# A change to a kernel

A Trainium2 kernel in Tile for eight cores. Each change is traced through the code before it is run; then its result is given, and at the end why.

## The inputs

From the reference program:

~~~python
D_MODEL = 1024
BATCH = 1
SEQ = 256
DEPTH = 1
HEAD_DIM = 64
N_HEADS = D_MODEL // HEAD_DIM
N_HEADS_MOBA = N_HEADS // 2
N_HEADS_DIL = N_HEADS - N_HEADS_MOBA
MOBA_BLOCK = 256
MOBA_TOPK = 3
Q_BLOCK = 128
DILATED_BRANCHES = ((128, 1), (512, 4), (2048, 16))
D_FF = ((8 * D_MODEL // 3 + 255) // 256) * 256
ROPE_THETA = 10000.0
RMS_EPS = 1e-6
NEG_INF = -1e30
ATTN_SCALE = 1.0 / math.sqrt(HEAD_DIM)
kernel_name = "hybrid_moba_dilated_parallel_heads"
_drawn_inputs = setup_float32
def setup_float32(seed: int = 0) -> dict:
    key = jax.random.key(0)
    ks = jax.random.split(key, 12)
    f32 = jnp.float32
    x = jax.random.normal(ks[0], (BATCH, SEQ, D_MODEL), f32)
    attn_norm = 1.0 + 0.02 * jax.random.normal(ks[1], (D_MODEL,), f32)
    w_in = jax.random.normal(ks[2], (D_MODEL, 3 * D_MODEL), f32) * D_MODEL ** -0.5
    moba_out_norm = 1.0 + 0.02 * jax.random.normal(ks[3], (N_HEADS_MOBA * HEAD_DIM,), f32)
    dil_out_norm = 1.0 + 0.02 * jax.random.normal(ks[4], (N_HEADS_DIL * HEAD_DIM,), f32)
    w_out = jax.random.normal(ks[5], (D_MODEL, D_MODEL), f32) * D_MODEL ** -0.5
    ffn_norm = 1.0 + 0.02 * jax.random.normal(ks[6], (D_MODEL,), f32)
    w_gate = jax.random.normal(ks[7], (D_MODEL, D_FF), f32) * D_MODEL ** -0.5
    w_up = jax.random.normal(ks[8], (D_MODEL, D_FF), f32) * D_MODEL ** -0.5
    w_down = jax.random.normal(ks[9], (D_FF, D_MODEL), f32) * D_FF ** -0.5
    final_norm = 1.0 + 0.02 * jax.random.normal(ks[10], (D_MODEL,), f32)
    return {"x": x, "attn_norm": attn_norm, "w_in": w_in,
            "moba_out_norm": moba_out_norm, "dil_out_norm": dil_out_norm,
            "w_out": w_out, "ffn_norm": ffn_norm, "w_gate": w_gate,
            "w_up": w_up, "w_down": w_down, "final_norm": final_norm}
def setup_float32(seed=0):
    import zlib
    import numpy as np
    out = dict(_drawn_inputs(seed))
    spreads = {}
    factors = {'moba_out_norm': 5.565, 'dil_out_norm': 5.325, 'ffn_norm': 4.907, 'final_norm': 2.935}
    for name, (base, spread) in spreads.items():
        noise = np.random.default_rng([zlib.crc32(name.encode()), seed]).standard_normal(out[name].shape)
        drawn = base * np.exp(spread * noise) if base else spread * noise
        out[name] = __import__('jax').numpy.asarray(drawn.astype(out[name].dtype))
    for name, factor in factors.items():
        out[name] = (out[name] * factor).astype(out[name].dtype)
    return out
def setup_inputs():
    return {k: jnp.asarray(v).astype(jnp.bfloat16) for k, v in setup_float32(0).items()}
~~~

## The kernel

This version passes the check below.

~~~python
import math
import numpy as np
import ml_dtypes
import concourse.bass as bass
import concourse.tile as tile
from concourse import mybir
BF = mybir.dt.bfloat16
F32 = mybir.dt.float32
ALU = mybir.AluOpType
ACTF = mybir.ActivationFunctionType
AX = mybir.AxisListType
ENG = mybir.EngineType
CORES = ("core_a", "core_b", "hbm")
EPS = 1e-6
def input_shard_spec():
    return {
        "w_out": (None, CORES),
        "w_gate": (None, CORES),
        "w_up": (None, CORES),
        "w_down": (CORES, None),
        "moba_out_norm": (("core_b", "hbm"),),
        "dil_out_norm": (("core_b", "hbm"),),
        "ffn_norm": (CORES,),
        "final_norm": (CORES,),
    }
def _rope_table():
    inv = (np.float32(10000.0) ** (-np.arange(0, 64, 2, dtype=np.float32) / np.float32(64))).astype(np.float32)
    ang = inv[:, None] * np.arange(256, dtype=np.float32)[None, :]
    cos, sin = np.cos(ang), np.sin(ang)
    c = np.concatenate([cos, cos, cos, cos], axis=0)
    s = np.concatenate([sin, -sin, sin, -sin], axis=0)
    t = np.stack([c, s], axis=1).reshape(128, 2, 2, 128).transpose(2, 0, 1, 3)
    return np.ascontiguousarray(t.reshape(2, 128, 256)).astype(ml_dtypes.bfloat16)
def _perms():
    ident = np.eye(128)
    e = np.arange(128)
    perm = np.zeros((128, 128))
    perm[e ^ 32, e] = 1.0
    return np.concatenate([ident, perm], axis=1).astype(ml_dtypes.bfloat16)
def _masks():
    q = np.arange(256)[:, None]
    k = np.arange(256)[None, :]
    rel = q - k
    causal = rel >= 0
    moba = np.where(causal, 0.0, -1e30)
    w = (causal & (rel <= 128)).astype(np.float64) + (causal & (rel % 4 == 0)) + (causal & (rel % 16 == 0))
    dil = np.where(w > 0, np.log(np.maximum(w, 1.0)), -1e30)
    both = []
    for i, m in enumerate((moba, dil)):
        m = m[128:]
        hi = m.astype(ml_dtypes.bfloat16)
        lo = np.where(m < -1.0, 0.0, m - hi.astype(np.float64)).astype(ml_dtypes.bfloat16)
        sel = np.zeros((128, 2))
        sel[:, i] = 1.0
        both.append(np.concatenate([hi, lo, sel.astype(ml_dtypes.bfloat16)], axis=1))
    return np.stack([both[0]] * 4 + [both[1]] * 4)
def kernel(tc, ins, outs):
    nc = tc.nc
    V, S, T, G = nc.vector, nc.scalar, nc.tensor, nc.gpsimd
    x, w_in = ins["x"], ins["w_in"]
    out = outs[0]
    rope_d = nc.inline_tensor(_rope_table(), name="rope_table")
    perm_d = nc.inline_tensor(_perms(), name="perm_table")
    mask_d = nc.inline_tensor(_masks(), name="mask_table")
    with tc.sbuf_pool(name="sb", bufs=1) as sb, tc.psum_pool(name="ps", bufs=8) as psp:
        def st(shape, dt, name):
            return sb.tile(shape, dt, name=name, tag=name)
        def pt(shape, dt, name):
            return psp.tile(shape, dt, name=name, tag="ps")
        allO = [st([128, 8, 128], BF, f"allO{b}") for b in range(2)]
        allS = [st([128, 8, 2], F32, f"allS{b}") for b in range(2)]
        allX = [st([128, 8, 128], BF, f"allX{b}") for b in range(2)]
        allXs = [st([128, 9, 1], F32, f"allXs{b}") for b in range(2)]
        allY = [st([128, 2, 8, 64], BF, f"allY{b}") for b in range(2)]
        allZ = [st([128, 2, 8, 64], BF, f"allZ{b}") for b in range(2)]
        allZs = [st([128, 9, 2], F32, f"allZs{b}") for b in range(2)]
        shared = [t[:] for t in allO + allX] + [t[:, :, 0:1] for t in allS] + [t[:, 0:8, :] for t in allXs + allZs]
        shared += [t[:, k] for t in allY + allZ for k in range(2)]
        with tc.manual_schedule(engines={ENG.PE, ENG.Activation, ENG.DVE, ENG.Pool, ENG.SP}), \
                tc.collective(replica_groups=[list(range(8))], shared_outs=shared, sems=18) as cc:
            cst = st([128, 2, 128], BF, "cst")
            pid = nc.sync.partition_id()
            x0 = st([128, 1024], BF, "x0")
            x1 = st([128, 1024], BF, "x1")
            xt = [x0, x1]
            S.dma_start(out=x0[:], in_=x[0, 0:128, :])
            avec = st([8, 128], BF, "avec")
            S.dma_start(out=avec[:], in_=ins["attn_norm"][:].rearrange("(c p) -> c p", p=128))
            S.dma_start(out=cst[:].rearrange("p a n -> p (a n)"), in_=perm_d[:, :])
            rope = [st([128, 2, 128], BF, f"rope{b}") for b in range(2)]
            ident, perm = cst[:, 0, :], cst[:, 1, :]
            zz = st([128, 128], BF, "zz")
            V.memset(zz[:], 0.0)
            def warm(n):
                dps = pt([128, 512], F32, "dps")
                for _ in range(n):
                    T.matmul(dps[:], lhsT=zz[:], rhs=zz[:].unsqueeze(1).to_broadcast([128, 4, 128]), start=True, stop=True)
            dmy = st([128, 1], F32, "dmy")
            S.activation(dmy[:], zz[:, 0:1], ACTF.Exp)
            ones = st([128, 128], BF, "ones")
            V.memset(ones[:], 1.0)
            nhalf = st([128, 2], F32, "nhalf")
            G.memset(nhalf[:], -0.5)
            permP = st([128, 2, 2, 128], BF, "permP")
            V.memset(permP[:], 0.0)
            vx = [st([128, 2, 192], BF, f"vx{b}") for b in range(2)]
            act = [st([128, 3, 128], BF, f"act{b}") for b in range(2)]
            wd = st([128, 3, 1024], BF, "wd")
            for b in range(2):
                G.memset(vx[b][:], 0.0)
                G.memset(act[b][:, 2, 96:128], 0.0)
                G.memset(allXs[b][:, 8:9, :], EPS)
                G.memset(allS[b][:, :, 1:2], EPS / 4)
                G.memset(allZs[b][:, 8:9, :], EPS / 2)
            win = st([128, 8, 3, 128], BF, "win")
            win_v = w_in[:, :].rearrange("(c p) (t n) -> p c t n", p=128, t=3)
            for c in range(0, 8, 4):
                for t in range(2):
                    nc.sync.dma_start(out=win[:, c:c + 4, t, :], in_=win_v[:, c:c + 4, t, bass.ds(pid * 128, 128)])
                if c == 0:
                    nc.sync.dma_start(out=rope[0][:].rearrange("p a n -> p (a n)"), in_=rope_d[0, :, :])
            nc.sync.dma_start(out=x1[:], in_=x[0, 128:256, :])
            mtab = st([128, 514], BF, "mtab")
            nc.sync.dma_start(out=mtab[:], in_=mask_d[bass.ds(pid, 1), :, :].rearrange("a p n -> p (a n)"))
            nc.sync.dma_start(out=win[:, :, 2, :], in_=win_v[:, :, 2, bass.ds(pid * 128, 128)])
            nc.sync.dma_start(out=rope[1][:].rearrange("p a n -> p (a n)"), in_=rope_d[1, :, :])
            ovec = st([3, 128], BF, "ovec")
            nc.sync.dma_start(out=ovec[0:1, :], in_=ins["moba_out_norm"][:].unsqueeze(0))
            nc.sync.dma_start(out=ovec[1:2, :], in_=ins["dil_out_norm"][:].unsqueeze(0))
            nc.sync.dma_start(out=ovec[2:3, :], in_=ins["ffn_norm"][:].unsqueeze(0))
            wout = st([128, 8, 128], BF, "wout")
            nc.sync.dma_start(out=wout[:], in_=ins["w_out"][:, :].rearrange("(c p) n -> p c n", p=128))
            xown = st([128, 2, 128], BF, "xown")
            nc.sync.dma_start(out=xown[:], in_=x[0, :, bass.ds(pid * 128, 128)].rearrange("(b p) n -> p b n", p=128))
            gfin = st([128, 128], BF, "gfin")
            wgu = st([128, 8, 2, 352], BF, "wgu")
            G.memset(wd[96:128, 2, :], 0.0)
            def load_gu(pieces):
                for c, t in pieces:
                    if True:
                        nm = ("w_gate", "w_up")[t]
                        nc.sync.dma_start(out=wgu[:, c:c + 2, t, :], in_=ins[nm][c * 128:(c + 2) * 128, :].rearrange("(c p) n -> p c n", p=128))
            def load_wd0():
                nc.sync.dma_start(out=wd[:, 0, :], in_=ins["w_down"][0:128, :])
            def load_wd1():
                nc.sync.dma_start(out=wd[:, 1, :], in_=ins["w_down"][128:256, :])
                nc.sync.dma_start(out=wd[0:96, 2, :], in_=ins["w_down"][256:352, :])
                nc.sync.dma_start(out=gfin[:], in_=ins["final_norm"][:].unsqueeze(0).to_broadcast([128, 128]))
            warm(6)
            gaps = pt([128, 8], BF, "gaps")
            T.transpose(gaps[:], avec[:], ident[0:8, 0:8])
            gA = st([128, 8], F32, "gA")
            V.tensor_copy(gA[:], gaps[:])
            kT = st([128, 256], BF, "kT")
            inc = {}
            def bc(k, dst, src, **kw):
                inc[k] = cc.remote_dma_broadcast_einops(dst, src, remote_sem=cc.sems[k], **kw)
            def wait(k, dst):
                cc.wait_inc(cc.sems[k], inc[k], acquire=[dst])
            AG = dict(repeat="R p f -> S p R f")
            gO = st([128, 1], F32, "gO")
            gF = st([128, 1], F32, "gF")
            def misc():
                ops = pt([128, 3], BF, "ops")
                T.transpose(ops[:], ovec[:], ident[0:3, 0:3])
                gt = st([128, 2], F32, "gt")
                yield "ops"
                V.tensor_tensor(gt[:], ops[:, 0:2], mtab[:, 512:514], ALU.mult)
                yield "gt"
                V.tensor_tensor(gO[:], gt[:, 0:1], gt[:, 1:2], ALU.add)
                yield "gO"
                V.tensor_copy(gF[:], ops[:, 2:3])
                yield "gF"
            x2b = [st([128, 128], BF, f"x2b{b}") for b in range(2)]
            x2l = [st([128, 128], BF, f"x2l{b}") for b in range(2)]
            def front(b):
                n = 128 * (b + 1)
                nd = 5 + b
                xpd = pt([128, nd, 128], BF, f"xpd{b}")
                xpa = pt([128, 8 - nd, 128], BF, f"xpa{b}")
                for c in range(8):
                    T.transpose(xpd[:, c, :] if c < nd else xpa[:, c - nd, :], xt[b][:, c * 128:(c + 1) * 128], ident)
                junk = st([128, 1024], BF, f"junk{b}")
                ss = [st([128, 1], F32, f"ssx{b}{i}") for i in range(2)]
                ce = st([128, 1], F32, f"ce{b}")
                r1 = st([128, 1], F32, f"r1{b}")
                xT = st([128, 8, 128], BF, f"xT{b}")
                hs = (512, 640)[b]
                def evd(lo, hi):
                    V.tensor_tensor(xT[:, lo:hi, :], xpd[:, lo:hi, :], gA[:, lo:hi].unsqueeze(2).to_broadcast([128, hi - lo, 128]), ALU.mult)
                def eva(c):
                    S.activation(xT[:, c, :], xpa[:, c - nd, :], ACTF.Identity, scale=gA[:, c:c + 1])
                def rpow():
                    V.scalar_tensor_tensor(ce[:], ss[0][:], EPS, ss[1][:], op0=ALU.add, op1=ALU.add)
                    G.tensor_tensor(r1[:], ce[:], nhalf[:, 0:1], ALU.pow)
                S.activation(junk[:, 0:hs], xt[b][:, 0:hs], ACTF.Square, scale=1.0 / 32, accum_out=ss[0][:])
                V.scalar_tensor_tensor(junk[:, hs:1024], xt[b][:, hs:1024], 1.0 / 1024, xt[b][:, hs:1024], op0=ALU.mult, op1=ALU.mult, accum_out=ss[1][:])
                yield "xt"
                if b == 0:
                    evd(0, 2)
                    rpow()
                    evd(2, nd)
                    for c in range(nd, 8):
                        eva(c)
                    for m in range(2):
                        for h in range(2):
                            V.tensor_copy(permP[:, m, h, h * 64:h * 64 + 64], cst[:, m, h * 64:h * 64 + 64])
                else:
                    evd(0, 3)
                    eva(6)
                    yield "xa"
                    rpow()
                    yield "r1"
                    evd(3, 6)
                    eva(7)
                yield "x"
                dr = st([128, 128], BF, f"dr{b}")
                cs = st([128, 2, 128], BF, f"cs{b}")
                qk = pt([128, 2, 128], F32, f"qk{b}") if b else None
                qkb = None if b else [pt([128, 128], F32, f"qk{b}{t}") for t in range(2)]
                rB = pt([128, 128], F32, f"rB{b}")
                def qkt(t):
                    return qk[:, t, :] if b else qkb[t][:]
                def rot():
                    T.matmul(rB[:], lhsT=ones[:], rhs=dr[:], start=True, stop=True)
                    V.tensor_tensor(cs[:], rB[:].unsqueeze(1).to_broadcast([128, 2, 128]), rope[b][:], ALU.mult)
                V.tensor_scalar(dr[:], ident, r1[:], None, op0=ALU.mult)
                if b == 1:
                    yield "dr"
                for i, (c4, t) in enumerate(((0, 0), (0, 1), (4, 0), (4, 1))):
                    if b == 1 and i > 0:
                        yield f"qk{i}"
                    for c in range(c4, c4 + 4):
                        T.matmul(qkt(t), lhsT=win[:, c, t, :], rhs=xT[:, c, :], start=(c == 0 and (i == 0 or b == 0)), stop=(c == 7 and (i == 3 or b == 0)))
                    if b == 0 and i == 1:
                        rot()
                    if b == 0 and i < 3:
                        warm(1)
                yield "qk"
                if b == 1:
                    rot()
                    yield "cs"
                u = st([128, 2, 128], BF, f"u{b}")
                w = st([128, 2, 128], BF, f"w{b}")
                if b == 0:
                    for t in range(2):
                        V.tensor_tensor(u[:, t, :], qkt(t), cs[:, 0, :], ALU.mult)
                        V.tensor_tensor(w[:, t, :], qkt(t), cs[:, 1, :], ALU.mult)
                else:
                    V.tensor_tensor(u[:], qk[:], cs[:, 0, :].unsqueeze(1).to_broadcast([128, 2, 128]), ALU.mult)
                    yield "u"
                    V.tensor_tensor(w[:], qk[:], cs[:, 1, :].unsqueeze(1).to_broadcast([128, 2, 128]), ALU.mult)
                yield "w"
                rpk = pt([128, 128], F32, f"rpk{b}")
                rpq = pt([128, 2, 128], F32, f"rpq{b}")
                for i, (uu, m) in enumerate(((u, 0), (w, 1))):
                    for h in range(2):
                        T.matmul(rpq[:, h, :], lhsT=permP[:, m, h, :], rhs=uu[:, 0, :], start=(i == 0 and h == 0), stop=(i == 1 and h == 1))
                    if b == 1:
                        T.matmul(rpk[:], lhsT=cst[:, m, :], rhs=uu[:, 1, :], start=(i == 0), stop=(i == 1))
                if b == 0:
                    for i, (uu, m) in enumerate(((u, 0), (w, 1))):
                        T.matmul(rpk[:], lhsT=cst[:, m, :], rhs=uu[:, 1, :], start=(i == 0), stop=(i == 1))
                yield "rp"
                qp = st([128, 2, 128], BF, f"qp{b}")
                S.activation(qp[:], rpq[:], ACTF.Identity, scale=0.125)
                V.tensor_copy(kT[:, b * 128:(b + 1) * 128], rpk[:])
                yield "rope"
                sp = [pt([128, n], F32, f"s{b}{h}") for h in range(2)]
                mo = 256 - n
                for h in range(2):
                    for i in range(2):
                        T.matmul(sp[h][:], lhsT=ident, rhs=mtab[:, i * 256 + mo:i * 256 + 256], start=(i == 0), stop=False)
                yield "mask"
                for h in range(2):
                    T.matmul(sp[h][:], lhsT=qp[:, h, :], rhs=kT[:, 0:n], start=False, stop=True)
                yield "Smm"
                negm = [st([128, 1], F32, f"negm{b}{h}") for h in range(2)]
                sm = [st([128, 1], F32, f"sm{b}{h}") for h in range(2)]
                P = [st([128, n], BF, f"P{b}{h}") for h in range(2)]
                for h in range(2):
                    V.tensor_reduce(negm[h][:], sp[h][:], axis=AX.X, op=ALU.max, negate=True)
                    S.activation(P[h][:], sp[h][:], ACTF.Exp, bias=negm[h][:], accum_out=sm[h][:])
                    yield f"n{h}"
                vp = pt([128, 128], F32, f"vp{b}")
                for c in range(8):
                    T.matmul(vp[:], lhsT=xT[:, c, :], rhs=win[:, c, 2, :], start=(c == 0), stop=(c == 7))
                S.activation(vx[b][:, :, 0:64], vp[:].rearrange("p (h e) -> p h e", h=2), ACTF.Identity, scale=r1[:])
                yield "vp"
                ri = [st([128, 1], F32, f"ri{b}{h}") for h in range(2)]
                Pn = [st([128, n], BF, f"Pn{b}{h}") for h in range(2)]
                PT = [st([128, b + 1, 128], BF, f"PT{b}{h}") for h in range(2)]
                for h in range(2):
                    V.reciprocal(ri[h][:], sm[h][:])
                    V.tensor_scalar(Pn[h][:], P[h][:], ri[h][:], None, op0=ALU.mult)
                    yield f"pn{h}"
                    ptp = pt([128, b + 1, 128], BF, f"ptp{b}{h}")
                    for kb in range(b + 1):
                        T.transpose(ptp[:, kb, :], Pn[h][:, kb * 128:(kb + 1) * 128], ident)
                    V.tensor_copy(PT[h][:], ptp[:])
                    yield f"pT{h}"
                op = pt([128, 2, 64], F32, f"o{b}")
                oT = pt([128, 128], F32, f"oT{b}")
                vf = [vx[kb][:].rearrange("p h e -> p (h e)") for kb in range(b + 1)]
                for h in range(2):
                    for kb in range(b + 1):
                        T.matmul(op[:, h, :], lhsT=PT[h][:, kb, :], rhs=vx[kb][:, h, 0:64], start=(h == 0 and kb == 0), stop=(h == 1 and kb == b))
                for h in range(2):
                    for kb in range(b + 1):
                        T.matmul(oT[:], lhsT=vf[kb][:, h * 128:h * 128 + 128], rhs=PT[h][:, kb, :], start=(h == 0 and kb == 0), stop=(h == 1 and kb == b))
                yield "PV"
                jo = st([128, 128], F32, f"jo{b}")
                sO = st([128, 1], F32, f"sO{b}")
                S.activation(jo[:], op[:].rearrange("p h e -> p (h e)"), ACTF.Square, scale=1.0 / math.sqrt(512.0), accum_out=sO[:])
                bc(2 + b, allS[b][:, :, 0:1], sO[:], **AG)
                OT = st([128, 128], BF, f"OT{b}")
                V.tensor_scalar(OT[:], oT[:], gO[:], None, op0=ALU.mult)
                bc(b, allO[b][:], OT[:], **AG)
                yield "OT"
            def wstage(b):
                wait(2 + b, allS[b][:, :, 0:1])
                ms = st([128, 2], F32, f"ms{b}")
                V.tensor_reduce(ms[:], allS[b][:].rearrange("p (g c) a -> p g (c a)", g=2), axis=AX.X, op=ALU.add)
                r = st([128, 2], F32, f"r2{b}")
                G.tensor_tensor(r[:], ms[:], nhalf[:], ALU.pow)
                yield "r"
                dgr = st([128, 2, 128], BF, f"dgr{b}")
                for g in range(2):
                    V.tensor_scalar(dgr[:, g, :], ident, r[:, g:g + 1], None, op0=ALU.mult)
                yield "dgr"
                wait(b, allO[b][:])
                wp = [pt([128, 128], F32, f"wp{b}{g}") for g in range(2)]
                for g in range(2):
                    for c in range(4):
                        T.matmul(wp[g][:], lhsT=allO[b][:, 4 * g + c, :], rhs=wout[:, 4 * g + c, :], start=(c == 0), stop=(c == 3))
                wps = st([128, 2, 128], BF, f"wps{b}")
                S.copy(wps[:, 0, :], wp[0][:])
                yield "wp"
                V.tensor_copy(wps[:, 1, :], wp[1][:])
                tp = pt([128, 128], F32, f"x2t{b}")
                T.matmul(tp[:], lhsT=xown[:, b, :], rhs=ident, start=True, stop=False)
                yield "wps"
                for g in range(2):
                    T.matmul(tp[:], lhsT=wps[:, g, :], rhs=dgr[:, g, :], start=False, stop=(g == 1))
                yield "x2T"
                payX = st([128, 128], BF, f"payX{b}")
                V.tensor_scalar(payX[:], tp[:], gF[:], None, op0=ALU.mult)
                bc(4 + b, allX[b][:], payX[:], **AG)
                j = st([128, 128], BF, f"jx2{b}")
                S.activation(j[:], tp[:], ACTF.Square, scale=1.0 / 32)
                yield "payX"
                xq = pt([128, 1], F32, f"xq{b}")
                T.matmul(xq[:], lhsT=j[:], rhs=ones[:, 0:1], start=True, stop=True)
                xs = st([128, 1], F32, f"xs{b}")
                V.tensor_copy(xs[:], xq[:])
                bc(12 + b, allXs[b][:, 0:8, :], xs[:], **AG)
                yield "xs"
                t1 = st([128, 128], F32, f"t1{b}")
                V.scalar_tensor_tensor(t1[:], wp[0][:], r[:, 0:1], xown[:, b, :], op0=ALU.mult, op1=ALU.add)
                yield "t1"
                x2f = st([128, 128], F32, f"x2f{b}")
                V.scalar_tensor_tensor(x2f[:], wp[1][:], r[:, 1:2], t1[:], op0=ALU.mult, op1=ALU.add)
                yield "x2f"
                V.tensor_copy(x2b[b][:], x2f[:])
                V.tensor_tensor(x2l[b][:], x2f[:], x2b[b][:], ALU.subtract)
                yield "x2l"
            CH = ((0, 128), (128, 256), (256, 352))
            rf = [st([128, 1], F32, f"rf{b}") for b in range(2)]
            gu = {}
            actT = [st([128, 3, 128], BF, f"actT{b}") for b in range(2)]
            def fstat(b):
                wait(4 + b, allX[b][:])
                wait(12 + b, allXs[b][:, 0:8, :])
                ms = st([128, 1], F32, f"mf{b}")
                V.tensor_reduce(ms[:], allXs[b][:, :, 0], axis=AX.X, op=ALU.add)
                G.tensor_tensor(rf[b][:], ms[:], nhalf[:, 0:1], ALU.pow)
            def xc(b, c):
                return allX[b][:, c, :]
            def guc(b, j, c0=0, c1=8):
                lo, hi = CH[j]
                if c0 == 0:
                    gu[b, j, "p"] = pt([128, 2, hi - lo], F32, f"gu{b}{j}")
                p = gu[b, j, "p"]
                for c in range(c0, c1):
                    T.matmul(p[:], lhsT=xc(b, c), rhs=wgu[:, c, :, lo:hi], start=(c == 0), stop=(c == 7))
                gu[b, j] = (p[:, 0, :], p[:, 1, :])
            def guall(b, c0, c1):
                if c0 == 0:
                    gu[b] = [pt([128, 352], F32, f"gu{b}{t}") for t in range(2)]
                ps = gu[b]
                for c in range(c0, c1):
                    for t in range(2):
                        T.matmul(ps[t][:], lhsT=xc(b, c), rhs=wgu[:, c, t, :], start=(c == 0), stop=(c == 7))
                for j, (lo, hi) in enumerate(CH):
                    gu[b, j] = (ps[0][:, lo:hi], ps[1][:, lo:hi])
            gst = {}
            def actA(b, j):
                lo, hi = CH[j]
                gst[b, j] = st([128, hi - lo], F32, f"gs{b}{j}")
                S.activation(gst[b, j][:], gu[b, j][0], ACTF.Silu, scale=rf[b][:])
            def actB(b, j):
                lo, hi = CH[j]
                V.tensor_tensor(act[b][:, j, 0:hi - lo], gst[b, j][:], gu[b, j][1], ALU.mult)
            def actc(b, j):
                actA(b, j)
                actB(b, j)
            def tr(b, j):
                ap = pt([128, 128], BF, f"at{b}{j}")
                T.transpose(ap[:], act[b][:, j, :], ident)
                if b == 1 and j > 0:
                    V.tensor_copy(actT[b][:, j, :], ap[:])
                else:
                    S.copy(actT[b][:, j, :], ap[:])
            yp = {}
            def down(b, j):
                for k in range(2):
                    for i in range(2):
                        if j == 0:
                            yp[b, k, i] = pt([128, 4, 64], F32, f"y{b}{k}{i}")
                        T.matmul(yp[b, k, i][:], lhsT=actT[b][:, j, :], rhs=wd[:, j, :].rearrange("p (i s k f) -> p k i s f", i=2, k=2, f=64)[:, k, i], start=(j == 0), stop=(j == 2))
            def ysend(b):
                for k in range(2):
                    if k == 1:
                        yield
                    ys = st([128, 8, 64], BF, f"ys{b}{k}")
                    V.tensor_scalar(ys[:, 0:4], yp[b, k, 0][:], rf[b][:], None, op0=ALU.mult)
                    S.activation(ys[:, 4:8], yp[b, k, 1][:], ACTF.Identity, scale=rf[b][:])
                    bc(6 + 2 * b + k, allY[b][:, k], ys[:].rearrange("p s f -> p (s f)"), rearrange="R p (S f) -> S p R f", sizes=dict(f=64))
            zp = {}
            zs = [st([128, 2], F32, f"zs{b}") for b in range(2)]
            def red0(b):
                for k in range(2):
                    zp[b, k] = pt([128, 64], F32, f"z{b}{k}")
                    for i, t in enumerate((x2b[b], x2l[b])):
                        T.matmul(zp[b, k][:], lhsT=ident, rhs=t[:, k * 64:k * 64 + 64], start=(i == 0), stop=False)
            def redmm(b, k):
                wait(6 + 2 * b + k, allY[b][:, k])
                for r in range(8):
                    T.matmul(zp[b, k][:], lhsT=ident, rhs=allY[b][:, k, r, :], start=False, stop=(r == 7))
            def redsq(b, k):
                j = st([128, 64], F32, f"jx3{b}{k}")
                S.activation(j[:], zp[b, k][:], ACTF.Square, scale=1.0 / 32, accum_out=zs[b][:, k:k + 1])
                if k == 1:
                    bc(16 + b, allZs[b][:, 0:8, :], zs[b][:], **AG)
            def redpay(b, k):
                payZ = st([128, 64], BF, f"payZ{b}{k}")
                V.tensor_tensor(payZ[:], zp[b, k][:], gfin[:, k * 64:k * 64 + 64], ALU.mult)
                bc((10, 14)[k] + b, allZ[b][:, k], payZ[:], **AG)
            ro = [st([128, 1], F32, f"ro{b}") for b in range(2)]
            def fina(b):
                wait(16 + b, allZs[b][:, 0:8, :])
                ms = st([128, 1], F32, f"mo{b}")
                V.tensor_reduce(ms[:], allZs[b][:].rearrange("p r k -> p (r k)"), axis=AX.X, op=ALU.add)
                rv = st([128, 1], F32, f"rv{b}")
                V.reciprocal(rv[:], ms[:])
                S.activation(ro[b][:], rv[:], ACTF.Sqrt)
            def finb(b):
                for k in range(2):
                    wait((10, 14)[k] + b, allZ[b][:, k])
                ot = st([128, 8, 2, 64], BF, f"ot{b}")
                for h in range(2):
                    V.tensor_scalar(ot[:, 4 * h:4 * h + 4], allZ[b][:, :, 4 * h:4 * h + 4, :].rearrange("p k r f -> p r k f"), ro[b][:], None, op0=ALU.mult)
                    if b == 1:
                        (nc.sync, S)[h].dma_start(out=out[0, b * 128:(b + 1) * 128, h * 512:(h + 1) * 512], in_=ot[:, 4 * h:4 * h + 4].rearrange("p r k f -> p (r k f)"))
                    elif h == 0:
                        fina(1)
                if b == 0:
                    nc.sync.dma_start(out=out[0, b * 128:(b + 1) * 128, :], in_=ot[:].rearrange("p r k f -> p (r k f)"))
            f0, f1 = front(0), front(1)
            def adv(f, name):
                got = next(f)
                assert got == name, (got, name)
            w0, w1, mi = wstage(0), wstage(1), misc()
            adv(f0, "xt")
            adv(f0, "x")
            warm(1)
            adv(f0, "qk")
            adv(f0, "w")
            adv(f0, "rp")
            adv(f0, "rope")
            adv(f1, "xt")
            adv(f0, "mask")
            adv(f0, "Smm")
            adv(f1, "xa")
            adv(f0, "n0")
            adv(f1, "r1")
            adv(f0, "n1")
            adv(f1, "x")
            adv(f0, "vp")
            adv(mi, "ops")
            adv(f0, "pn0")
            adv(f1, "dr")
            adv(f1, "qk1")
            adv(f1, "qk2")
            adv(mi, "gt")
            adv(f0, "pT0")
            adv(f1, "qk3")
            adv(f0, "pn1")
            adv(f0, "pT1")
            adv(f1, "qk")
            adv(f1, "cs")
            adv(mi, "gO")
            adv(mi, "gF")
            adv(f1, "u")
            adv(f0, "PV")
            load_gu([(0, 0), (0, 1), (2, 0)])
            adv(f0, "OT")
            V.memset(wgu[0:1, 2, 1, 0:1], 0.0)
            load_gu([(2, 1), (4, 0), (4, 1), (6, 0), (6, 1)])
            adv(f1, "w")
            adv(f1, "rp")
            adv(w0, "r")
            adv(f1, "rope")
            adv(f1, "mask")
            adv(f1, "Smm")
            adv(w0, "dgr")
            adv(w0, "wp")
            adv(f1, "n0")
            adv(w0, "wps")
            adv(f1, "n1")
            adv(f1, "vp")
            adv(w0, "x2T")
            adv(w0, "payX")
            adv(f1, "pn0")
            V.memset(wd[0:1, 0, 0:1], 0.0)
            load_wd0()
            adv(f1, "pT0")
            adv(w0, "xs")
            adv(f1, "pn1")
            adv(f1, "pT1")
            S.activation(dmy[:], zz[:, 0:1], ACTF.Silu)
            warm(1)
            adv(w0, "t1")
            adv(f1, "PV")
            adv(f1, "OT")
            V.memset(wd[0:1, 1, 0:1], 0.0)
            load_wd1()
            adv(w0, "x2f")
            fstat(0)
            guc(0, 0)
            adv(w1, "r")
            actc(0, 0)
            adv(w0, "x2l")
            adv(w1, "dgr")
            guc(0, 1)
            actA(0, 1)
            adv(w1, "wp")
            adv(w1, "wps")
            tr(0, 0)
            guc(0, 2, 0, 2)
            adv(w1, "x2T")
            guc(0, 2, 2, 8)
            adv(w1, "payX")
            adv(w1, "xs")
            actB(0, 1)
            actc(0, 2)
            tr(0, 1)
            down(0, 0)
            tr(0, 2)
            down(0, 1)
            down(0, 2)
            adv(w1, "t1")
            adv(w1, "x2f")
            adv(w1, "x2l")
            fstat(1)
            y0, y1 = ysend(0), ysend(1)
            next(y0)
            next(y0, None)
            guc(1, 0)
            actc(1, 0)
            red0(0)
            guc(1, 1)
            actc(1, 1)
            tr(1, 0)
            guc(1, 2)
            actA(1, 2)
            S.activation(dmy[:], zz[:, 0:1], ACTF.Sqrt)
            tr(1, 1)
            down(1, 0)
            actB(1, 2)
            tr(1, 2)
            down(1, 1)
            down(1, 2)
            next(y1)
            next(y1, None)
            for k in range(2):
                redmm(0, k)
                redpay(0, k)
                redsq(0, k)
            red0(1)
            redmm(1, 0)
            redpay(1, 0)
            redsq(1, 0)
            redmm(1, 1)
            redsq(1, 1)
            redpay(1, 1)
            fina(0)
            finb(0)
            finb(1)
~~~

## The check

Each version is built for the chip and then run in the instruction-level simulator with its race detector on. The run must end, and the outputs must be finite and agree with the reference within bounds. A version can fail by a data race, a semaphore race, a deadlock, NaN or inf, wrong values, a read of memory that it has not written, or a refusal by the build. The simulator fills memory that was never written with NaN and refuses most reads of bytes that still belong to an earlier tile. Tile gives a tile its slot at its first write; tiles of one tag take their slots in the order in which the code first writes them, while other ready work may be reordered; a deadlock over slots is found when the kernel is built.

## Change 1, to the kernel above

~~~diff
--- before.py
+++ after.py
@@ -176,16 +176,12 @@
             def front(b):
                 n = 128 * (b + 1)
                 nd = 5 + b
-                xpd = pt([128, nd, 128], BF, f"xpd{b}")
-                xpa = pt([128, 8 - nd, 128], BF, f"xpa{b}")
-                for c in range(8):
-                    T.transpose(xpd[:, c, :] if c < nd else xpa[:, c - nd, :], xt[b][:, c * 128:(c + 1) * 128], ident)
                 junk = st([128, 1024], BF, f"junk{b}")
                 ss = [st([128, 1], F32, f"ssx{b}{i}") for i in range(2)]
                 ce = st([128, 1], F32, f"ce{b}")
                 r1 = st([128, 1], F32, f"r1{b}")
                 xT = st([128, 8, 128], BF, f"xT{b}")
-                hs = (512, 640)[b]
+                hs = (512, 704)[b]
                 def evd(lo, hi):
                     V.tensor_tensor(xT[:, lo:hi, :], xpd[:, lo:hi, :], gA[:, lo:hi].unsqueeze(2).to_broadcast([128, hi - lo, 128]), ALU.mult)
                 def eva(c):
@@ -195,6 +191,11 @@
                     G.tensor_tensor(r1[:], ce[:], nhalf[:, 0:1], ALU.pow)
                 S.activation(junk[:, 0:hs], xt[b][:, 0:hs], ACTF.Square, scale=1.0 / 32, accum_out=ss[0][:])
                 V.scalar_tensor_tensor(junk[:, hs:1024], xt[b][:, hs:1024], 1.0 / 1024, xt[b][:, hs:1024], op0=ALU.mult, op1=ALU.mult, accum_out=ss[1][:])
+                yield "sq"
+                xpd = pt([128, nd, 128], BF, f"xpd{b}")
+                xpa = pt([128, 8 - nd, 128], BF, f"xpa{b}")
+                for c in range(8):
+                    T.transpose(xpd[:, c, :] if c < nd else xpa[:, c - nd, :], xt[b][:, c * 128:(c + 1) * 128], ident)
                 yield "xt"
                 if b == 0:
                     evd(0, 2)
@@ -222,14 +223,20 @@
                 def qkt(t):
                     return qk[:, t, :] if b else qkb[t][:]
                 def rot():
-                    T.matmul(rB[:], lhsT=ones[:], rhs=dr[:], start=True, stop=True)
+                    if b == 0:
+                        T.matmul(rB[:], lhsT=ones[:], rhs=dr[:], start=True, stop=True)
                     V.tensor_tensor(cs[:], rB[:].unsqueeze(1).to_broadcast([128, 2, 128]), rope[b][:], ALU.mult)
-                V.tensor_scalar(dr[:], ident, r1[:], None, op0=ALU.mult)
                 if b == 1:
+                    S.activation(dr[:], ident, ACTF.Identity, scale=r1[:])
                     yield "dr"
+                else:
+                    V.tensor_scalar(dr[:], ident, r1[:], None, op0=ALU.mult)
                 for i, (c4, t) in enumerate(((0, 0), (0, 1), (4, 0), (4, 1))):
                     if b == 1 and i > 0:
                         yield f"qk{i}"
+                        if i == 2:
+                            T.matmul(rB[:], lhsT=ones[:], rhs=dr[:], start=True, stop=True)
+                            yield "rB"
                     for c in range(c4, c4 + 4):
                         T.matmul(qkt(t), lhsT=win[:, c, t, :], rhs=xT[:, c, :], start=(c == 0 and (i == 0 or b == 0)), stop=(c == 7 and (i == 3 or b == 0)))
                     if b == 0 and i == 1:
@@ -264,6 +271,7 @@
                 yield "rp"
                 qp = st([128, 2, 128], BF, f"qp{b}")
                 S.activation(qp[:], rpq[:], ACTF.Identity, scale=0.125)
+                yield "qp"
                 V.tensor_copy(kT[:, b * 128:(b + 1) * 128], rpk[:])
                 yield "rope"
                 sp = [pt([128, n], F32, f"s{b}{h}") for h in range(2)]
@@ -292,11 +300,14 @@
                 PT = [st([128, b + 1, 128], BF, f"PT{b}{h}") for h in range(2)]
                 for h in range(2):
                     V.reciprocal(ri[h][:], sm[h][:])
+                    yield f"ri{h}"
                     V.tensor_scalar(Pn[h][:], P[h][:], ri[h][:], None, op0=ALU.mult)
                     yield f"pn{h}"
+                for h in range(2):
                     ptp = pt([128, b + 1, 128], BF, f"ptp{b}{h}")
                     for kb in range(b + 1):
                         T.transpose(ptp[:, kb, :], Pn[h][:, kb * 128:(kb + 1) * 128], ident)
+                    yield f"T{h}"
                     V.tensor_copy(PT[h][:], ptp[:])
                     yield f"pT{h}"
                 op = pt([128, 2, 64], F32, f"o{b}")
@@ -321,12 +332,13 @@
                 wait(2 + b, allS[b][:, :, 0:1])
                 ms = st([128, 2], F32, f"ms{b}")
                 V.tensor_reduce(ms[:], allS[b][:].rearrange("p (g c) a -> p g (c a)", g=2), axis=AX.X, op=ALU.add)
+                yield "ms"
                 r = st([128, 2], F32, f"r2{b}")
                 G.tensor_tensor(r[:], ms[:], nhalf[:], ALU.pow)
                 yield "r"
                 dgr = st([128, 2, 128], BF, f"dgr{b}")
                 for g in range(2):
-                    V.tensor_scalar(dgr[:, g, :], ident, r[:, g:g + 1], None, op0=ALU.mult)
+                    G.tensor_scalar(dgr[:, g, :], ident, r[:, g:g + 1], None, op0=ALU.mult)
                 yield "dgr"
                 wait(b, allO[b][:])
                 wp = [pt([128, 128], F32, f"wp{b}{g}") for g in range(2)]
@@ -346,9 +358,10 @@
                 payX = st([128, 128], BF, f"payX{b}")
                 V.tensor_scalar(payX[:], tp[:], gF[:], None, op0=ALU.mult)
                 bc(4 + b, allX[b][:], payX[:], **AG)
+                yield "payX"
                 j = st([128, 128], BF, f"jx2{b}")
                 S.activation(j[:], tp[:], ACTF.Square, scale=1.0 / 32)
-                yield "payX"
+                yield "jx"
                 xq = pt([128, 1], F32, f"xq{b}")
                 T.matmul(xq[:], lhsT=j[:], rhs=ones[:, 0:1], start=True, stop=True)
                 xs = st([128, 1], F32, f"xs{b}")
@@ -369,7 +382,6 @@
             gu = {}
             actT = [st([128, 3, 128], BF, f"actT{b}") for b in range(2)]
             def fstat(b):
-                wait(4 + b, allX[b][:])
                 wait(12 + b, allXs[b][:, 0:8, :])
                 ms = st([128, 1], F32, f"mf{b}")
                 V.tensor_reduce(ms[:], allXs[b][:, :, 0], axis=AX.X, op=ALU.add)
@@ -378,6 +390,8 @@
                 return allX[b][:, c, :]
             def guc(b, j, c0=0, c1=8):
                 lo, hi = CH[j]
+                if c0 == 0 and j == 0:
+                    wait(4 + b, allX[b][:])
                 if c0 == 0:
                     gu[b, j, "p"] = pt([128, 2, hi - lo], F32, f"gu{b}{j}")
                 p = gu[b, j, "p"]
@@ -412,8 +426,8 @@
                 else:
                     S.copy(actT[b][:, j, :], ap[:])
             yp = {}
-            def down(b, j):
-                for k in range(2):
+            def down(b, j, ks=(0, 1)):
+                for k in ks:
                     for i in range(2):
                         if j == 0:
                             yp[b, k, i] = pt([128, 4, 64], F32, f"y{b}{k}{i}")
@@ -471,36 +485,44 @@
                 got = next(f)
                 assert got == name, (got, name)
             w0, w1, mi = wstage(0), wstage(1), misc()
+            adv(f0, "sq")
             adv(f0, "xt")
             adv(f0, "x")
             warm(1)
             adv(f0, "qk")
             adv(f0, "w")
             adv(f0, "rp")
+            adv(f0, "qp")
+            adv(f1, "sq")
             adv(f0, "rope")
             adv(f1, "xt")
             adv(f0, "mask")
             adv(f0, "Smm")
             adv(f1, "xa")
             adv(f0, "n0")
+            adv(f0, "n1")
             adv(f1, "r1")
-            adv(f0, "n1")
             adv(f1, "x")
             adv(f0, "vp")
             adv(mi, "ops")
-            adv(f0, "pn0")
+            adv(f0, "ri0")
             adv(f1, "dr")
             adv(f1, "qk1")
+            adv(f0, "pn0")
+            adv(f0, "ri1")
+            adv(mi, "gt")
+            adv(f0, "pn1")
+            adv(f0, "T0")
             adv(f1, "qk2")
-            adv(mi, "gt")
+            adv(f1, "rB")
             adv(f0, "pT0")
+            adv(f0, "T1")
+            adv(mi, "gO")
+            adv(mi, "gF")
+            adv(f0, "pT1")
             adv(f1, "qk3")
-            adv(f0, "pn1")
-            adv(f0, "pT1")
             adv(f1, "qk")
             adv(f1, "cs")
-            adv(mi, "gO")
-            adv(mi, "gF")
             adv(f1, "u")
             adv(f0, "PV")
             load_gu([(0, 0), (0, 1), (2, 0)])
@@ -509,55 +531,68 @@
             load_gu([(2, 1), (4, 0), (4, 1), (6, 0), (6, 1)])
             adv(f1, "w")
             adv(f1, "rp")
+            adv(f1, "qp")
+            adv(w0, "ms")
             adv(w0, "r")
+            adv(w0, "dgr")
             adv(f1, "rope")
             adv(f1, "mask")
             adv(f1, "Smm")
-            adv(w0, "dgr")
             adv(w0, "wp")
             adv(f1, "n0")
             adv(w0, "wps")
             adv(f1, "n1")
             adv(f1, "vp")
             adv(w0, "x2T")
+            adv(f1, "ri0")
             adv(w0, "payX")
+            adv(w0, "jx")
+            S.activation(dmy[:], zz[:, 0:1], ACTF.Silu)
             adv(f1, "pn0")
+            adv(f1, "ri1")
             V.memset(wd[0:1, 0, 0:1], 0.0)
             load_wd0()
+            adv(f1, "pn1")
+            warm(1)
+            adv(f1, "T0")
+            adv(w0, "xs")
+            warm(1)
             adv(f1, "pT0")
-            adv(w0, "xs")
-            adv(f1, "pn1")
+            adv(f1, "T1")
             adv(f1, "pT1")
-            S.activation(dmy[:], zz[:, 0:1], ACTF.Silu)
+            adv(w0, "t1")
             warm(1)
-            adv(w0, "t1")
+            guc(0, 0, 0, 2)
             adv(f1, "PV")
             adv(f1, "OT")
             V.memset(wd[0:1, 1, 0:1], 0.0)
             load_wd1()
+            guc(0, 0, 2, 8)
+            fstat(0)
             adv(w0, "x2f")
-            fstat(0)
-            guc(0, 0)
+            adv(w1, "ms")
             adv(w1, "r")
+            adv(w1, "dgr")
             actc(0, 0)
-            adv(w0, "x2l")
-            adv(w1, "dgr")
             guc(0, 1)
             actA(0, 1)
             adv(w1, "wp")
+            tr(0, 0)
+            guc(0, 2, 0, 4)
             adv(w1, "wps")
-            tr(0, 0)
-            guc(0, 2, 0, 2)
+            actB(0, 1)
             adv(w1, "x2T")
-            guc(0, 2, 2, 8)
+            guc(0, 2, 4, 8)
             adv(w1, "payX")
-            adv(w1, "xs")
-            actB(0, 1)
-            actc(0, 2)
+            adv(w1, "jx")
+            adv(w0, "x2l")
             tr(0, 1)
             down(0, 0)
+            actc(0, 2)
+            down(0, 1, (0,))
             tr(0, 2)
-            down(0, 1)
+            down(0, 1, (1,))
+            adv(w1, "xs")
             down(0, 2)
             adv(w1, "t1")
             adv(w1, "x2f")
~~~

### Trace

1. The diff, hunk by hunk.
- `front`: transposes into `xpd`/`xpa` move behind a new yield "sq"; `hs` for b=1 becomes 704.
- `rot`: for b=1 the `rB` matmul moves into the qk loop at i=2; `dr1` goes to ScalarE.
- New yields "qp", "ri{h}" and "T{h}"; the softmax loop splits in two.
- `wstage`: yields "ms" and "jx"; `dgr` goes to GpSimd.
- `fstat` loses `wait(4 + b, allX[b][:])`; `guc` gains it at j=0, c0=0.
- `down` takes `ks`; the driver order changes, so the order of first writes under PSUM tag "ps" changes.

2. Do the `adv` names match the yields? For f0 the code gives sq, xt, x, qk, w, rp, qp, rope, mask, Smm, n0, n1, vp, ri0, pn0, ri1, pn1, T0, pT0, T1, pT1, PV, OT, and the driver asks for these in that order. For f1: sq, xt, xa, r1, x, dr, qk1, qk2, rB, qk3, qk, cs, u, w, rp, qp, rope, mask, Smm, n0, n1, vp, then the same tail. The driver agrees. w0 and w1 run ms, r, dgr, wp, wps, x2T, payX, jx, xs, t1, x2f, x2l. No assertion fires.

3. Split of the square sum. For b=1 ScalarE covers columns 0 to 703 and VectorE `junk[:, hs:1024]` covers 704 to 1023. Together that is 1024 columns, each once, with factors (1/32)² and 1/1024. `ss[0]` and `ss[1]` are both written at "sq", before `rpow` reads them at "r1". The value is unchanged.

4. Is `dr1` ready for `rB1`? `S.activation(dr[:], ident, ACTF.Identity, scale=r1[:])` runs at "dr"; `r1` was written by GpSimd at "r1". The operands are SBUF bf16 with a [128,1] fp32 scale, which ScalarE takes. The matmul is at i=2, after "qk2", so `dr1` is written first; `cs` reads `rB` at "cs", after the matmul. For b=0 the matmul still sits in `rot`, after the VectorE `dr`.

5. `rB1` runs while the qk1 accumulation is open: does its start=True clear that group's bits? The Trainium skill (PSUM page) says first_mm clears only the 2 KiB bank containing the output. `qk1` and `rB1` are separate live tiles, each padded to a bank. The qk1 group has start at i=0 only and stop at i=3; t=1 finds clear bits and overwrites. The same separation covers `guc(0,0,0,2)`, the PV matmuls, then `guc(0,0,2,8)`: gu00 starts at c=0, stops at c=7, and the PV tiles are elsewhere.

6. `dgr` on GpSimd: `G.tensor_scalar(dgr[:, g, :], ident, r[:, g:g + 1], ...)`. Input, scalar and output are all SBUF, so the ban on PSUM access is not met. `r` is written by GpSimd just before. The skill's GPSIMD page warns about a following Pool instruction reading partitions another core wrote; here each partition reads its own row, and Tile also tracks this dependency. The reader is PE at "x2T", after "dgr" in both w0 and w1.

7. Moved wait. For b=0, `bc(4, allX[0]...)` is issued at payX of w0, so `inc[4]` exists; `guc(0,0,0,2)` comes later and executes `wait(4, allX[0][:])` before its c=0 matmul. `guc(0,0,2,8)`, `guc(0,1)` and `guc(0,2)` have no wait but follow it. For b=1, `fstat(1)` waits only on sem 13 (sent at w1 "xs"), and `guc(1,0)` waits on sem 5 before reading. `xc` is the only reader of allX. Every semaphore keeps one increment source and one wait, and each buffer receives one round, so no increment can meet another wait.

8. Can the eight cores block each other? Every wait follows, in code order, its own core's matching send, and all cores run the same order. `wait(4)` now stands before OT of f1, which sends sems 1 and 3, but sem 4 needs only payX, issued earlier on every core. Following any blocked instruction leads backwards in the code, so there is no cycle.

9. PSUM slots. Strict rotation of eight is tested first. In the earlier version wp00, wp01, x2t0, vp1, ptp10, xq0, ptp11, a dps, o1 and oT1 follow one another; oT1 would need wp01, last read at x2f, which came after OT. That version builds, so slots are taken from whatever is free, and the bound is live tiles at each first write.
- f1 "xt" and f0 "mask": xpd1, xpa1, s00, s01; rpq0 and rpk0 have been read. Four.
- T0 to T1 of f0: ops, qk1, ptp00, rB1, then ptp01 with ptp00 read. About four.
- w0 "wps": wp00, wp01, s11, x2t0, with s10 read. Four.
- PV of f1: wp01, gu00, o1, oT1; wp00 was read at t1. Four.
- w1 "wps": gu01, wp10, wp11, gu02, x2t1. Five.
- `down(0,0)`: wp10, wp11, gu02 and four y tiles. Seven; x2t1 was freed at "jx", gu01 at `actB(0,1)` and at01 by its copy.
- `tr(0,2)`: gu02 was freed by `actc(0,2)`; wp10, wp11, four y, at02. Seven.
- w1 "xs": at02 copied; xq1 makes seven.
- `guc(1,0)`: all y tiles were read by `ysend(0)`. From here the order is as before.
The peak is seven against eight, and every freeing read lies earlier in the code than the write that needs it.

10. FFN order. `rf[0]` comes from `fstat(0)`, before `actc(0,0)`. `actA(0,1)` writes gs01 before `actB(0,1)`. `tr(0,1)` follows `actB(0,1)`; `tr(0,2)` follows `actc(0,2)`. `down(0,1,(0,))` and `(1,)` together cover k=0,1 after `tr(0,1)`, and j=0 created all four y tiles. j=2 closes them last. `wd` piece 0 is loaded before `down(0,0)`, and pieces 1 and 2 before `down(0,1)`.

11. Other moved readers: gO and gF are written before OT of f0 and payX of w0. x2l of w0 precedes `red0(0)`. `tp` is read by VectorE, then by ScalarE at "jx"; this same-bank pair of two engines within one tile is serialised by Tile. `ri1` before `pn1` uses its own tiles; `PT[h]` is complete before PV. The early Silu writes only `dmy`, after all Exp calls.

12. Weighing. No fault was met. The riskiest new access is the early read of `allX[0]` by `guc(0, 0, 0, 2)`, closed by `if c0 == 0 and j == 0: wait(4 + b, allX[b][:])`; second is the seven-bank peak around `down(0,0)`. The forecast is a pass; what remains open is the builder's handling of the GpSimd `tensor_scalar` and of slot choice.

Verdict before the run: it passes the check (chance of passing: 88 in 100).

### Result

The version passed the check.

## Why change 1 passed

A near version failed with a data race:

~~~text
concourse.bass_interp.WorkerRaceCondition: Worker process crashed during simulation: 1 (exit code 1), 2 (exit code 1), 3 (exit code 1), 4 (exit code 1), 5 (exit code 1), 6 (exit code 1), 8 (exit code 1)
Worker 1 raised bass_rust.RaceCondition: Multi-core race on allX0_104: prior op issued by core 0, current op issued by core 0 (detected on core 0)
READ(allX0_104) without proper synchronization with prior op WRITE(allX0_104) that updates collective_4_88 to 2, but this READ only waited on collective_4_88 >= 0.
[cut]
~~~

From that version to this one:

~~~diff
--- before.py
+++ after.py
@@ -383,5 +383,4 @@
             actT = [st([128, 3, 128], BF, f"actT{b}") for b in range(2)]
             def fstat(b):
-                wait(4 + b, allX[b][:])
                 wait(12 + b, allXs[b][:, 0:8, :])
                 ms = st([128, 1], F32, f"mf{b}")
@@ -392,4 +391,6 @@
             def guc(b, j, c0=0, c1=8):
                 lo, hi = CH[j]
+                if c0 == 0 and j == 0:
+                    wait(4 + b, allX[b][:])
                 if c0 == 0:
                     gu[b, j, "p"] = pt([128, 2, hi - lo], F32, f"gu{b}{j}")
~~~

The easiest break is the early read of `allX[0]`. Change 1 puts `guc(0, 0, 0, 2)` before `PV` and `OT` of `f1`, and `fstat(0)` only after `guc(0, 0, 2, 8)`. The matmuls read `lhsT=xc(b, c)`, that is `allX[b][:, c, :]`, which all eight cores, this one included, fill through `bc(4 + b, allX[b][:], payX[:], **AG)`.

The deciding rule is a settled fact about the tools: `cc.wait_inc`, as called here, runs nothing itself, and of this core's accesses of the buffers in `acquire` only the later ones wait for the count. A declaration placed after a read therefore does not protect that read.

In the near version the declaration `wait(4 + b, allX[b][:])` stood in `fstat`, behind those matmuls. Its message fits: READ of `allX0_104` "only waited on collective_4_88 >= 0", against a WRITE that updates it to 2. The reading instruction is not named; the c=0 matmul of `guc(0, 0, 0, 2)` is likely.

This version declares the wait inside `guc` under `if c0 == 0 and j == 0:`, before its first matmul. Every later `guc` call for the same `b` comes after it. For b=1, `guc(1, 0)` declares semaphore 5 before reading `allX[1]`, so the removal from `fstat` loses nothing.

On a chip. No chip run of this version is shown, and a pass in the simulator leaves that open.

The trace in hindsight. The forecast was right. Step 7 decided it: it found the moved wait, the order of the `guc` calls and `xc` as the only reader of `allX`.

Two statements in step 7 are false. "executes `wait(4, allX[0][:])`": the call executes nothing; it makes later reads of `allX[0]` wait. "one increment source": eight senders each add 2 to a receiver's semaphore. The single wait per semaphore is right.

The PSUM recount agrees: seven live tiles at `down(0,0)`, `tr(0,2)` and w1 "xs", against eight.

The result settles both doubts of step 12 for this build and simulator: `G.tensor_scalar` on SBUF operands was accepted, and a slot choice without deadlock was found.

To carry over. When a change moves a reader of a remotely written buffer earlier, check that the `wait_inc` naming that buffer in `acquire` is declared in code before the first moved read, since the call holds back only later accesses.
